# A change to a kernel

A Trainium2 kernel in Tile. Each change is traced through the code before it is run; then its result is given, and at the end why.

## The inputs

From the reference program:

~~~python
D_MODEL = 1024
BATCH = 1
SEQ = 2048
DEPTH = 1
HEAD_DIM = 64
N_HEADS = D_MODEL // HEAD_DIM
N_SB_HEADS = N_HEADS // 2
N_CA_HEADS = N_HEADS - N_SB_HEADS
D_SB = N_SB_HEADS * HEAD_DIM
D_CA = N_CA_HEADS * HEAD_DIM
D_IN = 3 * D_SB + 3 * D_CA
D_FF = 4 * D_MODEL
CHUNK = 64
LEFT_CHUNKS = 8
BAND = (LEFT_CHUNKS + 1) * CHUNK
REL_CLIP = 128
N_REL = 2 * REL_CLIP + 1
Q_BLOCK = 128
EPS = 1e-6
NEG_INF = -1e30
kernel_name = "hybrid_stickbreak_chunkrel_adaln_encoder"
_drawn_inputs = setup_inputs
def setup_inputs(seed: int = 0) -> dict:
    key = jax.random.key(seed)
    ks = jax.random.split(key, 16)
    f32 = jnp.float32
    x = jax.random.normal(ks[0], (BATCH, SEQ, D_MODEL), f32)
    c = jax.random.normal(ks[1], (BATCH, D_MODEL), f32)
    g_norm1 = 1.0 + 0.01 * jax.random.normal(ks[2], (DEPTH, D_MODEL), f32)
    w_in = jax.random.normal(ks[3], (DEPTH, D_MODEL, D_IN), f32) * D_MODEL ** -0.5
    g_q = 1.0 + 0.01 * jax.random.normal(ks[4], (DEPTH, HEAD_DIM), f32)
    g_k = 1.0 + 0.01 * jax.random.normal(ks[5], (DEPTH, HEAD_DIM), f32)
    rel_bias = 0.1 * jax.random.normal(ks[6], (DEPTH, N_CA_HEADS, N_REL), f32)
    w_o = jax.random.normal(ks[7], (DEPTH, D_MODEL, D_MODEL), f32) * D_MODEL ** -0.5
    g_norm2 = 1.0 + 0.01 * jax.random.normal(ks[8], (DEPTH, D_MODEL), f32)
    w1 = jax.random.normal(ks[9], (DEPTH, D_MODEL, D_FF), f32) * D_MODEL ** -0.5
    w2 = jax.random.normal(ks[10], (DEPTH, D_FF, D_MODEL), f32) * D_FF ** -0.5
    w_ada = jax.random.normal(ks[11], (DEPTH, D_MODEL, 6 * D_MODEL), f32) * (0.5 * D_MODEL ** -0.5)
    b_ada = 0.01 * jax.random.normal(ks[12], (DEPTH, 6 * D_MODEL), f32)
    return {"x": x, "c": c, "g_norm1": g_norm1, "w_in": w_in, "g_q": g_q, "g_k": g_k,
            "rel_bias": rel_bias, "w_o": w_o, "g_norm2": g_norm2, "w1": w1, "w2": w2,
            "w_ada": w_ada, "b_ada": b_ada}
def setup_inputs(seed=0):
    import zlib
    import numpy as np
    out = dict(_drawn_inputs(seed))
    spreads = {}
    factors = {'g_norm1': 8.0, 'g_q': 8.0, 'g_k': 8.0, 'rel_bias': 8.0, 'g_norm2': 8.0, 'b_ada': 3.443}
    for name, (base, spread) in spreads.items():
        noise = np.random.default_rng([zlib.crc32(name.encode()), seed]).standard_normal(out[name].shape)
        drawn = base * np.exp(spread * noise) if base else spread * noise
        out[name] = __import__('jax').numpy.asarray(drawn.astype(out[name].dtype))
    for name, factor in factors.items():
        out[name] = (out[name] * factor).astype(out[name].dtype)
    return out
~~~

## The kernel

This version passes the check below. Parts that the changes do not touch are left out, as marked.

~~~python
from contextlib import ExitStack
from itertools import product
import concourse.bass as bass
import concourse.tile as tile
from concourse import mybir
from concourse.masks import make_identity
from concourse._compat import with_exitstack
F32 = mybir.dt.float32
F32R = mybir.dt.float32r
BF16 = mybir.dt.bfloat16
AF = mybir.ActivationFunctionType
ALU = mybir.AluOpType
# ... lines 13 to 21 left out
KT = D // P
# ... lines 23 to 37 left out
        pl, tag, bufs = self.homes.pop(0)
        self.homes.append((pl, tag, bufs))
        return pl.tile(shape, dtype, tag=tag, name=name, bufs=bufs)
class Later:
    def __init__(self):
        self.jobs = []
    def add(self, ticks, job):
        self.jobs.append([ticks, job])
    def tick(self):
        for j in self.jobs:
            j[0] -= 1
        now = [j for j in self.jobs if j[0] <= 0]
        self.jobs = [j for j in self.jobs if j[0] > 0]
        for j in now:
            j[1]()
    def flush(self):
        while self.jobs:
            self.jobs.pop(0)[1]()
@with_exitstack
def encoder_kernel(ctx, tc, xT, c, g1, g2, w_in, w_rest, gqk, bias, w_o, w1, w2, w_ada, b_ada, out):
    nc = tc.nc
    act, dve, pool, sp = nc.scalar, nc.vector, nc.gpsimd, nc.sync
# ... lines 60 to 63 left out
    dram = ctx.enter_context(tc.tile_pool(name="dram", bufs=1, space=DRAM))
# ... lines 65 to 75 left out
        return {i: dram.tile(shape, F32, name=name + "_".join(map(str, i))) for i in product(*map(range, counts))}
# ... lines 77 to 102 left out
    small = {t: [cols[:, 8 * (4 * i + j) : 8 * (4 * i + j) + 1] for j in range(4)] for i, t in enumerate(("m0", "m1", "l", "r"))}
# ... lines 104 to 106 left out
    later = Later()
# ... lines 108 to 152 left out
        pr = pp.tile([P, TB], F32, tag="ps", name=f"pr{tg}")
# ... lines 154 to 156 left out
    def norm_apply(which, x, k, dst, pl, tg):
        j = 3 * which * KT + k
        a, b = aff[:, which, k : k + 1], mod[:, j : j + 1]
        hi, lo = dst[k][:, 0, :], dst[k][:, 1, :]
# ... lines 161 to 167 left out
    def store_qk(kind, ca, ps, st, pair, tb, g=None):
        if g is None:
# ... lines 170 to 173 left out
        at = (ca, tb, pair)
        sp.dma_start(scr_k[at].rearrange("l d t -> d l t") if kind else scr_q[at], st.bitcast(F32))
# ... lines 176 to 179 left out
    def load_residual(g, n, pl):
        xr = temp(f"xr{g}_{n}") if drain else pl.tile([P, TB], F32, tag="xr", name=f"xr{g}_{n}")
# ... lines 182 to 186 left out
    if True:
# ... lines 188 to 247 left out
        def pump():
            while coming and free[0]:
                weight_parts(*coming.pop(0))
        scales = []
        def scale_last():
            for x in scales:
                x[0] += 1
            while scales and scales[0][0] == 2:
# ... lines 256 to 258 left out
        def project(key, tb, ht, last):
# ... lines 260 to 280 left out
            for tt in range(4):
# ... lines 282 to 291 left out
                if kind == 2:
# ... lines 293 to 296 left out
                    for hf, sv in enumerate(svs):
# ... lines 298 to 322 left out
                if tt == 3:
# ... lines 324 to 328 left out
                    for n in range(4):
                        later.add(3 + n // 2, lambda n=n: turn(n))
                yield
        def prepare_wo(n):
            raw = stp.tile([P, KT, P], F32, tag="bg", name=f"wo{n}", bufs=2)
            sp.dma_start(raw, w_o[n])
            def rest():
                hi, lo = (stp.tile([P, KT, P], F32R, tag="st", name=f"wo{x}{n}") for x in "hl")
                split(hi, lo, raw)
                for l, w in enumerate((hi, lo)):
# ... lines 339 to 349 left out
        jobs = [(0, 3, 3), (0, 6, 3), (0, 6, 2), (2, 3, 2), (2, 2, 2), (0, 8, 3), (0, 8, 2), (2, 0, 2), (2, 1, 2)]
        jobs += [(0, p, t) for p in (4, 10) for t in (3, 2)]
        jobs += [(1, p, t) for p, t in ((6, 1), (6, 0), (8, 1), (8, 0), (4, 1))]
        keys = list(dict.fromkeys((f, p) for f, p, _ in jobs))
        loads = [(key, m) for key in keys for m in range(1 if key[1] < 4 else 2)]
        count = {key: 4 if key[1] < 4 else KT for key in keys}
        def load_raws(*q):
            while loads and len(raws) - sum(len(wts.get(k, ())) >= (4 if k[1] < 4 else 4 * m + 4) for k, m in raws) < 3:
                load_raw(*loads.pop(0), *q)
        def load_x(tb, q=None):
            xts[tb] = []
            for k in range(KT):
                xt = xp.tile([P, TB], F32, tag="xt", name=f"xt{tb}_{k}")
                (q or sp).dma_start(xt, xT[k * P : (k + 1) * P, tb * TB : (tb + 1) * TB])
                xts[tb].append(xt)
        def start_norm(tb, wait, more):
            tg = f"a{tb}"
            acc = norm_sums(np_, lambda k: xts[tb][k], tg)
            def second():
                dg = norm_rstd(np_, pq, acc, tg)
                def third():
                    r = norm_spread(pq, dg, tg)
                    for k, x in enumerate(xts[tb]):
# ... lines 373 to 396 left out
        load_x(3, osp)
# ... lines 398 to 456 left out
        for k in range(KT):
# ... lines 458 to 475 left out
            if k == KT - 3:
                load_raw(*loads.pop(0), osp)
                load_x(2, osp)
# ... lines 479 to 481 left out
            for m, p in enumerate(first):
# ... lines 483 to 490 left out
        sp = osp
        load_raws()
        for m, p in enumerate(first):
# ... lines 494 to 502 left out
        def hook(job, n):
            if (job, n) == ((0, 3, 3), 1):
# ... lines 505 to 508 left out
            if (job, n) == ((0, 6, 3), 2):
                norms.flush()
                end_norm(2, h_tile(2), 0, KT // 2)
            if (job, n) == ((0, 6, 3), 3):
                end_norm(2, hts[2], KT // 2, KT)
            if (job, n) == ((0, 6, 2), 1):
                load_x(1)
            if (job, n) == ((0, 4, 3), 0):
                start_norm(1, 5, 3)
            if (job, n) == ((0, 10, 2), 0):
                norms.flush()
                end_norm(1, h_tile(1))
                load_x(0)
                behind.add(2, lambda: start_norm(0, 3, 2))
            if (job, n) == ((1, 6, 1), 2):
                norms.flush()
                end_norm(0, h_tile(0), 0, KT // 2)
            if (job, n) == ((1, 6, 1), 3):
                end_norm(0, hts[0], KT // 2, KT)
            if (job, n) == ((1, 6, 0), 1):
                sp.dma_start(scr_h, whole[0].bitcast(F32))
        def run_job(n):
            nonlocal credit
            key, t = jobs[n][:2], jobs[n][2]
            last = n + 1 == len(jobs) or jobs[n + 1][:2] != key
            load_raws()
            if last and key != keys[-1]:
                after = keys[keys.index(key) + 1]
                coming.extend((after, m) for m in range(len(wts.get(after, ())), count[after]))
            bank = project(key, t, hts[t], last)
            for b in range(2 if key[1] < 4 else 4):
                hook(jobs[n], b)
# ... lines 541 to 543 left out
                later.tick()
                credit += (2.4 if key[0] else 1.65) if key[1] > 3 else 1.0 * key[0]
                while todo and credit > 0:
                    cost, job = todo.pop(0)
                    job()
# ... lines 549 to 552 left out
        for n in range(len(jobs) - 1):
            run_job(n)
        for _, job in todo:
            job()
# ... lines 557 to 561 left out
    if True:
# ... lines 563 to 568 left out
        sp = nc.sync
# ... lines 570 to 603 left out
            def add():
                pool.tensor_tensor(o[rows, :], o[rows, :], tmp[rows, :], op=ALU.add)
                if u.h % 2:
                    wait(6 if u.g == 3 else 2, lambda: keep(u, o))
            soon.append(add)
        def wait(steps, job):
            soon.append(job if steps == 1 else lambda: wait(steps - 1, job))
        def keep(u, o):
            os = op.tile([P, 2, TB], F32R, tag="os", name=f"os{u.nm}", bufs=1)
            split(os[:, 0, :], os[:, 1, :], o, pool)
            q = act if u is units[-1] else sp
# ... lines 615 to 650 left out
        class SB(Unit):
# ... lines 652 to 659 left out
            def load(self):
                if self.first:
                    pend["q"] = load_q(0, self.h, self.g)
                    pend["last"] = [None] * 4
                self.q = pend["q"]
                self.carry = pend["last"]
                self.k = self.shared("k", lambda: load_k(0, self.h, self.c, 1, f"{self.g}_{self.c}"))
            def load_values(self):
                self.v = self.shared("v", lambda: load_v(0, self.h, self.c, 1, f"{self.g}_{self.c}"))
            def shared(self, what, get):
                if self.g < 3:
                    pend[what] = get()
# ... lines 672 to 680 left out
            def soft1(self, qi):
# ... lines 682 to 690 left out
                op, begin = (ALU.max, masked[:, :n]) if self.diag else (ALU.add, zero.to_broadcast([P, n]))
                dve.tensor_tensor_scan(
                    pt[:, 1 : n + 1], z[:, :n], begin, 1.0 if self.diag else before, op0=ALU.mult, op1=op,
# ... lines 694 to 702 left out
        class CA(Unit):
# ... lines 704 to 710 left out
            def load(self):
                h, g, nk = self.h, self.g, self.nk
                self.q = load_q(1, h, g)
                if g == 3:
                    k, self.bt = pend["ca"]
                    self.k = k[:, TB:]
                    return
                self.k = load_k(1, h, g, nk // TB, f"{g}")
                self.bt = op.tile([P, WIN], F32, tag="bias", name=f"bias{h}_{g}", bufs=2)
                n = min(WIN, nk)
                sp.dma_start(self.bt[:, :n], scr_b[h,][:, :n])
                pend["ca"] = self.k, self.bt
# ... lines 723 to 785 left out
        class Filler:
            def __init__(self, make, *x):
                self.tiles, self.ws, self.loaders = [], [], []
                self.gen = make(self, *x)
                self.src = next(self.gen)
            def fetch(self, n):
                while len(self.tiles) < n:
                    pl = (hx2, hxp, hxp)[turn[0] % 3]
                    turn[0] += 1
                    for k in range(len(self.tiles), len(self.tiles) + KT // 2):
                        t = pl.tile([P, 2, TB], F32R, tag="hx", name=f"fx{turn[0]}_{k}")
                        sp.dma_start(t.bitcast(F32), self.src(k))
                        self.tiles.append(t)
            def ahead(self):
                if self.src:
                    self.fetch(KT // 2)
                self.load()
            def load(self):
                if self.loaders:
                    self.ws.append(self.loaders.pop(0)())
            def first(self):
                while self.loaders:
                    self.load()
                return self.ws
            def moving(self):
                if self.src:
                    self.fetch(KT)
                return self.tiles
        def fill_qkv(self, tb, ht, pieces):
            self.tiles = ht or []
# ... lines 816 to 836 left out
            banks = [(n, j) for n, piece in enumerate(pieces) for j in range(4 if piece in wide else 2)]
            plan = {}
            for n, piece in enumerate(pieces[1:], 1):
                at, old = banks.index((n, 0)) - 1, pieces[n - 1]
                if piece not in wide:
                    times = [(at, 0), (at, 4 if old not in wide else 6 if old == wide[0] else 2)]
                elif old not in wide:
                    times = [(at - 3 + i, 2) for i in range(4)] + [(at, 0), (at, 4)]
                else:
                    times = [(at, 0), (at, 4), (at, 5), (at, 6), (at, 7), (at, 6)]
                for t, job in zip(times, loads(piece)):
                    plan.setdefault(t, []).append((n, job))
# ... lines 849 to 854 left out
            for at, (n, j) in enumerate(banks):
                piece, w = pieces[n], parts[n]
                last = at + 1 == len(banks) or not banks[at + 1][1]
# ... lines 858 to 860 left out
                for k in range(KT):
                    for m, job in plan.pop((at, k), ()):
                        parts[m].update(job())
                    if at + 1 == len(banks) and k in (0, 4):
                        yield "ahead"
                    for i, (a, b) in enumerate(((0, 0), (0, 1), (1, 0))):
# ... lines 867 to 872 left out
                def keep():
# ... lines 874 to 876 left out
                    else:
# ... lines 878 to 881 left out
                        for hf, sv in enumerate(svs):
# ... lines 883 to 892 left out
        def outproj(self, g):
            def load(n):
                w = ring.tile([P, 2, KT, P], F32R, tag="r8", name=f"ow{g}_{n}")
                sp.dma_start(w.bitcast(F32), scr_wo[n,])
                return w
            self.loaders = [lambda n=n: load(n) for n in range(2)]
# ... lines 899 to 903 left out
            for n in range(KT):
# ... lines 905 to 907 left out
                if n + 2 < KT:
                    ws.append(load(n + 2))
# ... lines 910 to 915 left out
                for k in range(KT):
                    for i, (l, m) in enumerate(((0, 0), (0, 1), (1, 0))):
# ... lines 918 to 922 left out
        def finish_row(g, n, ps, xr):
# ... lines 924 to 934 left out
            def add(sq):
                pool.tensor_tensor(rows[g], rows[g], sq, op=ALU.add)
                if n == KT - 1:
                    later.add(3, second)
            def second():
                pv = norm_columns(dense, rows[g], f"m{g}")
                def powers():
                    y = norm_powers(op, pv, f"m{g}")
                    later.add(2, lambda: spread(y))
                later.add(1, powers)
            def spread(y):
                dg = norm_diagonal(op, y, f"m{g}")
                later.add(2, lambda: third(dg))
            def third(dg):
# ... lines 949 to 951 left out
                later.add(1, lambda: dve.tensor_copy(rows[g], pr))
# ... lines 953 to 956 left out
        STEPS = 4
# ... lines 958 to 970 left out
        def fill(part, more=0):
# ... lines 972 to 975 left out
            while credit >= 1 and filler and not rest:
                got = next(filler[0].gen, None)
                if got is None:
# ... lines 979 to 990 left out
        def force(f):
# ... lines 992 to 994 left out
            return None if got is None else callable(got)
        def load(u):
            need = (10,) if u.ca else (2, 3, 0, 1) + ((4,) if u.g == 0 else ())
            if u.g < 2:
                while not all((p, u.g) in have for p in need):
                    for job in soon:
                        job()
                    soon.clear()
                    force(filler[0])
            u.load()
# ... lines 1005 to 1008 left out
        for u in units[:AHEAD]:
            load(u)
        for _ in range(2):
            filler[0].load()
        run_job(len(jobs) - 1)
        units[0].scores(0)
        later.flush()
# ... lines 1016 to 1031 left out
        steps = [(u, st) for u in units for st in range(STEPS)]
        turns = {STEPS * n: 4 if u.ca else 8 for n, u in enumerate(units) if n and u.ca != units[n - 1].ca}
        for i in range(len(steps) + LAG):
            if i % STEPS == 0:
                if i // STEPS + AHEAD < len(units):
                    load(units[i // STEPS + AHEAD])
# ... lines 1038 to 1040 left out
            front, fs = steps[i] if i < len(steps) else (None, 0)
            back, bs = steps[i - LAG] if i >= LAG else (None, 0)
# ... lines 1043 to 1045 left out
            if back is not None:
# ... lines 1047 to 1050 left out
            if front is not None:
                front.soft1(fs)
            while first:
# ... lines 1054 to 1057 left out
            if front is not None:
                front.soft2(fs)
            for job in done:
                job()
            while len(late) > AVLAG:
                value(*late.pop(0))
            if i + 1 < len(steps):
                u, st = steps[i + 1]
                u.scores(st)
            fill(front.weight if front else 0.6, turns.get(i, 0))
            later.tick()
        for u, j in late:
            value(u, j)
        while soon:
            soon.pop(0)()
        later.flush()
    sp = osp
    drain.append(True)
    ph.close()
    NP = DFF // P // 2
    HK = KT // 2
# ... lines 1079 to 1084 stand in the diff
    scr_t = {(i, pr): dram.tile([P, HP, CN], F32, name=f"scr_t{i}_{pr}") for i in DOUBLE for pr in (3, 5, 6, 7)}
    scr_hid = scratch("scr_hid", [P, 2, TB], 2, 8, NP // 2)
    scr_s = scratch("scr_s", [P, 2, TB], 7, NP // 2)
    pm = ctx.enter_context(ExitStack())
    if True:
        opp = pm.enter_context(tc.tile_pool(name="opp", bufs=8, side="right"))
        tp = pm.enter_context(tc.tile_pool(name="tp", bufs=7, side="right"))
        spare = pm.enter_context(tc.tile_pool(name="spare", bufs=1, side="right"))
        accp = pm.enter_context(tc.tile_pool(name="accp", bufs=12, side="right"))
        hop = {k: pm.enter_context(tc.tile_pool(name=f"hop{k}", bufs=1, side="right")) for k in range(2)}
        np2 = pm.enter_context(tc.tile_pool(name="np2", bufs=2, side="right"))
        pp = Banks(zb, zb, ab, db, zb, zb, ab, db)
        fresh, seeded = Banks(zb, zb, db), Banks(ab)
        def operand(src, nm, eng=None, dst=None):
            o = opp.tile([P, 2, TB], F32R, tag="op", name=f"op{nm}") if dst is None else dst
            split(o[:, 0, :], o[:, 1, :], src, eng)
            return o
# ... lines 1102 to 1105 left out
        def column_sum(eng, out, a, b, op):
            eng.tensor_tensor(out, a, b, op=op)
            return out
        def temp(nm):
            return tp.tile([P, TB], F32, tag="t", name=f"t{nm}")
        def kept(nm):
            return accp.tile([P, TB], F32, tag="c", name=f"c{nm}")
        def bank(nm, banks=pp):
            return banks.tile([P, TB], F32, tag="ps", name=f"ps{nm}")
        steps, jobs = [], {}
        def at(n, job):
            jobs.setdefault(n, []).append(job)
        hops = {}
        def norm2(tb, step):
            acc = rp.tile([P, TB], F32, tag="r", name=f"r{tb}")
            xs = {}
            def load(k):
                xs[k] = temp(f"xn{tb}_{k}")
                sp.dma_start(xs[k], scr_x[tb, k])
            def add(k):
                x = xs.pop(k)
                act.activation(x if k else acc, x, AF.Square)
                if k:
                    dve.tensor_tensor(acc, acc, x, op=ALU.add)
            def second():
# ... lines 1131 to 1137 left out
                later.add(6, third)
            for k in range(KT):
                at(step + 3 * k, lambda k=k: load(k))
                at(step + 3 * k + 4, lambda k=k: add(k))
            at(step + 3 * KT + 4, lambda: later.add(3, second))
        def right_blocks(mb, k, home):
            y = {}
            tiles = [(nm, 2 * mb + tb, k + HK * kk) for nm, tb, kk in (("11", 1, 0), ("12", 0, 0), ("21", 1, 1), ("22", 0, 1))]
            def load():
                for nm, tb, kk in tiles:
                    y[nm] = home(f"y{mb}_{k}_{nm}")
                    sp.dma_start(y[nm], scr_x[tb, kk])
# ... lines 1150 to 1154 left out
            def less(nm, a, b):
                column_sum(dve, y[nm], y[a], y[b], ALU.subtract)
            def multiply():
                for nm, tb, kk in tiles:
                    dve.tensor_tensor(y[nm], y[nm], rows[tb], op=ALU.mult)
            def shift():
                for nm, tb, kk in tiles:
# ... lines 1162 to 1164 left out
            def scale():
                multiply()
                shift()
                begin()
            def begin():
# ... lines 1170 to 1173 left out
                low(1, "11")
                low(3, "22")
                less("11", "12", "11")
                high(5, "11")
                low(2, "21")
                less("12", "22", "12")
                high(7, "12")
            def rest():
                low(5, "11")
                less("22", "22", "11")
                high(6, "22")
                low(7, "12")
                less("21", "21", "22")
                high(4, "21")
                low(6, "22")
                low(4, "21")
# ... lines 1190 to 1195 stand in the diff
                pass
        class First(Step):
            pair, others = {}, {}
            def __init__(self, mb, j, i):
# ... lines 1200 to 1210 stand in the diff
                    t = raw_pair([P, 2, KT, P], F32, f"w1_{self.mb}_{j}")
                    for s in range(2):
                        d[s] = t[:, s]
                        sp.dma_start(d[s], w1[2 * j + s])
                        d[f"{s + 1}1"] = d[s][:, 0:HK, :].rearrange("p k f -> p (k f)")
                        d[f"{s + 1}2"] = d[s][:, HK:KT, :].rearrange("p k f -> p (k f)")
                return d
            def fetch(self, m=None):
# ... lines 1219 to 1225 stand in the diff
                home = HOME[i]
                if i in (1, 5):
                    d["ps", i] = bank(nm, fresh)
                ps, begun = d["ps", home], i not in (1, 5)
                for k in range(HK):
                    ks = slice(k * P, (k + 1) * P)
                    h = hops[i, k]
                    mm3(
                        ps, self.w[:, 0, ks], self.w[:, 1, ks], h[:, 0, :], h[:, 1, :],
                        k == 0 and not begun, k == HK - 1, begun,
                    )
                if i == 1:
                    d["ps", 6] = bank(f"{nm}_s", seeded)
                    act.copy(d["ps", 6], ps)
                if i in (5, 6):
                    d["p", i] = kept(f"p{nm}")
                    act.copy(d["p", i], ps)
                if i == 3:
                    d["c12"] = self.hidden(column_sum(dve, d["p", 6], ps, d["p", 6], ALU.add))
                if i == 7:
                    d["c22"] = self.hidden(column_sum(dve, d["p", 5], ps, d["p", 5], ALU.add), 3)
                if i == 2:
                    c11 = self.hidden(kept(f"y{nm}"), 1, ps)
                    def rest():
                        c12, c22 = d["c12"], d["c22"]
                        t1 = column_sum(dve, kept(f"a{nm}"), c12, c11, ALU.subtract)
                        self.keep(5, t1)
                        d["t2"] = column_sum(dve, kept(f"b{nm}"), c22, t1, ALU.subtract)
                        self.keep(6, d["t2"])
                        self.keep(7, column_sum(dve, c12, c22, c12, ALU.subtract))
                    later.add(3, rest)
                if i == 4:
                    c21 = self.hidden(kept(f"z{nm}"), 2, ps)
                    def end():
                        self.keep(4, column_sum(dve, kept(f"e{nm}"), c21, d["t2"], ALU.subtract))
                        del First.pair[self.mb, self.j]
                    later.add(3, end)
            def hidden(self, c, i=None, src=None):
                if src is not None:
                    act.activation(c, src, AF.Relu)
                def square():
                    if src is None:
                        act.activation(c, c, AF.Relu)
                    act.activation(c, c, AF.Square)
                    if i:
                        later.add(2, lambda: self.keep(i, c))
                later.add(2, square)
                return c
            def keep(self, i, src):
                dst = scr_hid[self.mb, i, self.j // 2][:, self.j % 2, :]
                o = First.others.pop((self.mb, self.j, i), None)
                if o is None:
                    sp.dma_start(dst, src)
                    return
                column_sum(dve, o, src, o, ALU.subtract)
                later.add(2, lambda: sp.dma_start(dst, o))
            def other(self, i):
                o = First.others[self.mb, self.j, i] = temp(f"o{self.nm}_{i}")
                sp.dma_start(o, scr_hid[1, i, self.j // 2][:, self.j % 2, :])
        def second_sums(j, step):
            t = []
            def load():
                t.append(raw_pair([P, 2, 2, TB], F32, f"w2s_{j}"))
                for s in range(2):
                    sp.dma_start(t[0][:, s].rearrange("p r n -> p (r n)"), w2[2 * j + s])
# ... lines 1291 to 1302 stand in the diff
            def __init__(self, mb, i, j):
                self.mb, self.i, self.j, self.nm = mb, i, j, f"{mb}_{i}_{j}"
            def load(self):
                mb, i, j = self.mb, self.i, self.j
                t = raw_pair([P, 2, 2, TB], F32, f"hw{self.nm}")
                h, w = t[:, 0], t[:, 1]
                sp.dma_start(h, scr_hid[mb, i, j // 2])
                if i in (1, 2, 4):
                    r, s = {1: (0, 0), 2: (0, 1), 4: (1, 1)}[i]
                    for q in range(2):
                        sp.dma_start(w[:, q, :], w2[2 * (j + q) + s][:, r * TB : (r + 1) * TB])
                else:
                    sp.dma_start(w, scr_s[i - 1 if i < 7 else 0, j // 2])
                Second.raws[mb, i, j // 2] = h, w
            def prepare(self):
                mb, i, j = self.mb, self.i, self.j
                h, w = Second.raws[mb, i, j // 2]
                self.h = operand(h[:, j % 2, :], f"h{self.nm}")
                self.w = operand(w[:, j % 2, :], f"v{self.nm}")
# ... lines 1322 to 1334 left out
            def out(self, n, ps):
                mb, i, d = self.mb, self.i, Second.whole
                if i == 1:
                    d["s", n] = kept(f"s{self.nm}_{n}")
                    act.copy(d["s", n], ps)
                if i == 6:
                    column_sum(dve, d["s", n], ps, d["s", n], ALU.add)
                if i == 5:
                    column_sum(dve, d["s", n], ps, d["s", n], ALU.add)
# ... lines 1344 to 1348 left out
        def update(mb, r, odd, loads, adds, home=None, last=False):
            xs = {}
            def fetch(n):
                xs[n] = x = (home or temp)(f"xu{mb}_{r}{odd}_{n}")
                sp.dma_start(x, scr_x[2 * mb + odd, HK * r + n])
            def add(n):
                x, row = xs[n], HK * r + n
                weigh(x, Second.whole["s", n], row)
                dst = rows_of(out, mb, row, odd) if last else scr_x[2 * mb + odd, row]
                later.add(3, lambda: sp.dma_start(dst, x))
            for n in range(HK):
                at(loads[n], lambda n=n: fetch(n))
                at(adds[n], lambda n=n: add(n))
        def plain(mb, i):
            f = len(steps)
            steps.extend(Second(mb, i, j) for j in range(NP))
# ... lines 1365 to 1378 left out
                else:
                    update(mb, 0, 0, spread(11, 12, 13, 14), spread(16, 17, 18, 19))
                    update(mb, 1, 0, spread(15, 16, 17, 21), spread(20, 21, 22, 25), None, True)
            return f
        def outer_sums(i, m, step):
            t = []
            def load():
                t.append(raw_pair([P, 2, 2, TB], F32, f"wt{i}_{m}"))
                for a in range(2):
                    if i in (3, 7):
                        sp.dma_start(t[0][:, a], scr_s[i - 1 if i < 7 else 0, HP // 2 * a + m])
                        continue
                    r, s = {2: (0, 1), 4: (1, 1)}[i]
                    j = HP * a + 2 * m
                    for q in range(2):
                        sp.dma_start(t[0][:, a, q, :], w2[2 * (j + q) + s][:, r * TB : (r + 1) * TB])
# ... lines 1395 to 1401 stand in the diff
            for n, x in enumerate(todo):
                at(step + n, lambda x=x: sums(*x))
        class Outer(Step):
            raws, banks, outs = {}, {}, {}
            def __init__(self, i, q, k):
                self.i, self.q, self.pr, self.k = i, q, OUTER[q], k
                self.nm = f"{i}_{self.pr}_{k}"
                self.tiles, self.frees = 2 - k % 2, 1 + k % 2
            def load(self):
                i, pr = self.i, self.pr
                t = Outer.raws[i, pr] = raw_pair([P, HP, CN], F32, f"l{self.nm}")
                if (i, pr) in scr_t:
                    sp.dma_start(t, scr_t[i, pr])
                    return
                a, h = {1: (0, 0), 2: (1, 0), 4: (1, 1)}[pr]
                if i in (3, 7):
                    for m in range(HP // 2):
                        src = scr_s[i - 1 if i < 7 else 0, HP // 2 * a + m]
                        sp.dma_start(t[:, 2 * m : 2 * m + 2], src[:, :, h * CN : (h + 1) * CN])
                    return
                r, s = {2: (0, 1), 4: (1, 1)}[i]
                src = w2.rearrange("(j s) p d -> s p j d", s=2)[s]
                sp.dma_start(t, src[:, HP * a : HP * (a + 1), r * TB + h * CN : r * TB + (h + 1) * CN])
            def prepare(self):
                i, k = self.i, self.k
                self.r = operand(halves[self.pr, k // 2][:, k % 2, :], f"r{self.nm}")
                if k % 2 == 0:
                    o = Outer.l = opp.tile([P, 2, 2, CN], F32R, tag="op", name=f"ol{self.nm}")
                    split(o[:, 0], o[:, 1], Outer.raws[i, self.pr][:, k : k + 2, :])
                self.l = Outer.l
            def run(self):
                pr, k = self.pr, self.k
                home = HOME[pr]
                for n in range(2):
                    if k == 0 and pr in (1, 5):
                        Outer.banks[pr, n] = bank(f"{self.nm}_{n}", fresh)
                    ps = Outer.banks[home, n]
                    ns = slice(n * P, (n + 1) * P)
                    begun = pr not in (1, 5)
                    mm3(
                        ps, self.l[:, 0, k % 2, ns], self.l[:, 1, k % 2, ns], self.r[:, 0, :], self.r[:, 1, :],
                        k == 0 and not begun, k == HP - 1, begun,
                    )
                if k == HP - 1:
                    for n in range(2):
                        self.end(n)
            def end(self, n):
# ... lines 1449 to 1452 left out
                for b, done in {5: (("22", 0),), 6: (("12", 0),), 3: (("12", 1),), 7: (("22", 1),), 2: (("11", 1),), 4: (("21", 1),)}.get(pr, ()):
                    for x, mb, row, odd, last in Outer.outs[b, n]:
                        weigh(x, ps, row)
                        if done:
                            dst = rows_of(out, mb, row, odd) if last else scr_x[2 * mb + odd, row]
                            later.add(2, lambda dst=dst, x=x: sp.dma_start(dst, x))
            def load_x(self, b):
                home = kept if self.i == 7 and b in ("22", "11") else temp
                for n in range(2):
                    Outer.outs[b, n] = []
                    for r, odd in {2: ((0, 1),), 3: ((0, 0),), 4: ((1, 1),), 7: ((1, 1), (1, 0))}[self.i]:
                        mb, row = 2 - int(b[1]), HK * r + 2 * (int(b[0]) - 1) + n
                        x = home(f"xo{self.i}_{b}_{n}{odd}")
                        sp.dma_start(x, scr_x[2 * mb + odd, row])
                        Outer.outs[b, n].append((x, mb, row, odd, self.i != 7 or (mb and not odd)))
        halves = {}
        def half(i, pr, g):
            mb, a = {1: (1, 0), 5: (0, 0), 3: (0, 1), 2: (1, 1)}[pr]
            t = halves[pr, g] = hop[g].tile([P, 2, TB], F32, tag=f"h{pr}_{g}", name=f"r{i}_{pr}_{g}")
            sp.dma_start(t, scr_hid[mb, i, HP // 2 * a + g])
        def half_sum(i, pr, g):
            x, y = {6: (3, 5), 7: (6, 1), 4: (2, 6)}[pr]
            t = hop[g].tile([P, 2, TB], F32, tag=f"h{pr}_{g}", name=f"r{i}_{pr}_{g}")
            column_sum(dve, t, halves[x, g], halves[y, g], ALU.subtract)
            halves[pr, g] = t
        def outer(i, plan):
            f = len(steps)
            steps.extend(Outer(i, q, k) for q in range(7) for k in range(HP))
            for g in range(HP // 2):
                for pr, (begin, gap) in plan["load"].items():
                    at(begin + gap * g, lambda pr=pr, g=g: half(i, pr, g))
                for pr, (begin, gap) in plan["sum"].items():
                    at(begin + gap * g, lambda pr=pr, g=g: half_sum(i, pr, g))
            for q in range(7):
# ... lines 1487 to 1493 stand in the diff
            def __init__(self, g, n, at):
                self.g, self.n = g, n
                self.tiles = 0 if at else KT
                self.frees = KT if at == KT - 1 else 0
            def fetch(self, *ks):
                for k in range(*ks):
                    m = Mixed.parts[k] = opp.tile([P, 2, TB], F32R, tag="op", name=f"opm{self.g}_{k}")
                    sp.dma_start(m.bitcast(F32), scr_m[self.g, k])
            def load(self):
                g, n = self.g, self.n
                self.w = resident.pop(n, None)
                if self.w is None:
                    self.w = ring.tile([P, 2, KT, P], F32R, tag="r8", name=f"wo{g}_{n}")
                    sp.dma_start(self.w.bitcast(F32), scr_wo[n,])
            def load_row(self):
                g, n = self.g, self.n
                self.xr = kept(f"xr{g}_{n}")
                sp.dma_start(self.xr, xT[n * P : (n + 1) * P, g * TB : (g + 1) * TB])
            def run(self):
                g, n = self.g, self.n
                w = self.w
                ps = bank(f"o{g}_{n}")
                for k in range(KT):
                    m = Mixed.parts[k]
                    mm3(ps, w[:, 0, k, :], w[:, 1, k, :], m[:, 0, :], m[:, 1, :], k == 0, k == KT - 1)
                self.then()
                residual(g, n, ps, self.xr)
                later.add(2, stores.pop())
        LEFT = 3
# ... lines 1523 to 1529 stand in the diff
            steps += [First(mb, j, i) for j in range(NP) for i in OUTER]
            end = len(steps)
            for j in range(NP):
                f = steps[begin + 7 * j]
                if mb:
                    second_sums(j, begin + 7 * j + 2)
                else:
                    outer_sums(DOUBLE[j // 4], j % 4, begin + 7 * j + 5)
                    if j < HP:
                        for i, n in ((3, 2), (2, 5), (7, 2), (4, 5)):
# ... lines 1540 to 1550 stand in the diff
                    begins = end + 1 + 10 * k
                    pieces = right_blocks(0, k, temp)
                    for n, m in ((0, 0), (4, 4), (5, 5), (6, 6), (7, 2), (9, 3)):
                        at(begins + n, pieces[m])
                for i in PLAIN:
                    plain(1, i)
                for n in range(end, len(steps), 2):
                    at(n - 7 - max(0, end + 4 - n) // 2, steps[n].load)
            else:
                at(begin - 8, steps[begin].load)
                at(begin - 6, steps[begin].fetch)
        def plain_loads(f, leads):
# ... lines 1563 to 1569 stand in the diff
        for i, p in ((7, 6), (2, 5), (3, None), (4, None)):
            f = outer(i, plan)
            e = len(steps)
            if p:
                plain_loads(plain(0, p), [12, 11, 11, 11, 9, 8])
            plan = {"load": {1: (f + 6, 2), 5: (f + 17, 2), 3: (f + 30, 2), 2: (f + 46, 2)}}
            plan["sum"] = {6: (e + 1 if i == 7 else f + 38, 2), 7: (e + 4, 2), 4: (e + 8, 2)}
        blocks = [right_blocks(1, k, kept if k else temp) for k in range(HK)]
        def some(k, *ns):
            for n in ns:
                blocks[k][n]()
        left = filler.pop(0)
        def row():
            while force(left) is False:
                pass
            while len(stores) > 2:
                stores.pop(0)()
            return force(left)
        steps[0].fetch(0, KT // 2)
# ... lines 1589 to 1591 left out
        steps[0].fetch(KT // 2, KT - 2)
        row()
        some(0, 1)
        steps[0].fetch(KT - 2, KT)
        row()
        some(0, 2)
        some(1, 0)
        while row() is not None:
            pass
        while stores:
            stores.pop(0)()
        hx.close()
        hop.update({k: pm.enter_context(tc.tile_pool(name=f"hop{k}", bufs=1)) for k in (2, 3)})
        for n in set(resident) - set(range(KT - LEFT, KT)):
            del resident[n]
        for m in range(LEFT):
            steps[m].load()
        pieces = ((0, 3), (1, 1)), ((1, 2), (2, 0)), ((1, 3), (2, 1)), ((2, 2), (3, 0)), ((2, 3), (3, 1)), ((3, 2),), ((3, 3),)
        for n, now in enumerate(pieces):
            for k, m in now:
                at(n, lambda k=k, m=m: some(k, m))
        ready, used = KT, 0
# ... lines 1614 to 1632 stand in the diff
        later.flush()
def _lay_out(i):
    import numpy as np
    rel = np.clip(np.arange(640)[None, :] - np.arange(P)[:, None], -128, 128) + 128
    col = lambda v: v.reshape(-1, P).T
    return {
        "xT": i["x"][0, ::-1].T,
        "c": i["c"][0],
        "g1": col(i["g_norm1"][0]),
        "g2": col(i["g_norm2"][0]),
        "w_in": i["w_in"][0][:, : 4 * CW].reshape(KT, P, 4, CW).transpose(2, 1, 0, 3),
        "w_rest": i["w_in"][0][:, 4 * CW :].reshape(KT, P, 4, TB).transpose(2, 1, 0, 3),
        "gqk": np.stack([np.concatenate([i[n][0]] * 2) for n in ("g_q", "g_k")], axis=1),
        "bias": i["rel_bias"][0][:, rel],
        "w_o": i["w_o"][0].reshape(KT, P, KT, P).transpose(2, 1, 0, 3),
        "w1": i["w1"][0].reshape(KT, P, DFF // P, P).transpose(2, 1, 0, 3),
# ... lines 1649 to 1668 left out
~~~

## The check

Each version is built for the chip and then run in the instruction-level simulator with its race detector on. The run must end, and the outputs must be finite and agree with the reference within bounds. A version can fail by a data race, a semaphore race, a deadlock, NaN or inf, wrong values, a read of memory that it has not written, or a refusal by the build. The simulator fills memory that was never written with NaN and refuses most reads of bytes that still belong to an earlier tile. Tile gives a tile its slot at its first write; tiles of one tag take their slots in the order in which the code first writes them, while other ready work may be reordered; a deadlock over slots is found when the kernel is built.

## Change 1, to the kernel above

~~~diff
--- before.py
+++ after.py
@@ -1079,6 +1079,7 @@
     PLAIN = (1, 6, 5)
     DOUBLE = (7, 2, 3, 4)
     OUTER = (1, 5, 6, 3, 7, 2, 4)
+    OUTER_NAME = {1: "11", 2: "12", 4: "22"}
     HOME = {1: 1, 2: 1, 5: 5, 3: 5, 6: 6, 7: 6, 4: 6}
     HP = NP // 2
     CN = TB // 2
@@ -1190,6 +1191,8 @@
             return load, scale, mixed, rest, multiply, shift, begin
         class Step:
             tiles = frees = 1
+            def ready(self):
+                return True
             def prepare(self):
                 pass
             def run(self):
@@ -1200,11 +1203,13 @@
                 self.mb, self.j, self.i, self.nm = mb, j, i, f"{mb}_{j}_{i}"
                 if mb and j == 0 and i in OUTER[:2]:
                     self.tiles = self.frees = 0
+            def ready(self):
+                return OUTER_NAME.get(self.i, self.i) in First.pair.get((self.mb, self.j), ())
             def prepare(self, home=None):
                 if (home is None) != (self.tiles > 0):
                     return
                 d, i = First.pair[self.mb, self.j], self.i
-                self.w = operand(d[{1: "11", 2: "12", 4: "22"}.get(i, i)], f"w{self.nm}", dst=home)
+                self.w = operand(d[OUTER_NAME.get(i, i)], f"w{self.nm}", dst=home)
             def load(self):
                 d, j = First.pair.setdefault((self.mb, self.j), {}), self.j
                 if not d:
@@ -1219,7 +1224,7 @@
                 d = self.load()
                 for n in range(4) if m is None else (m,):
                     pr, a, b, op = ((5, "21", "22", ALU.add), (6, 5, "11", ALU.subtract), (3, "12", 6, ALU.subtract), (7, "11", "21", ALU.subtract))[n]
-                    d[pr] = column_sum(pool if self.mb and self.j < 2 else dve, d["21"] if pr == 7 else temp(f"s{self.nm}_{pr}"), d[a], d[b], op)
+                    d[pr] = column_sum(dve, d["21"] if pr == 7 else temp(f"s{self.nm}_{pr}"), d[a], d[b], op)
                 return d
             def run(self):
                 d, i, nm = First.pair[self.mb, self.j], self.i, self.nm
@@ -1291,12 +1296,12 @@
             def out(i, dst, a, b, op):
                 tile = {nm: t[0][:, s, r, :] for nm, s, r in (("11", 0, 0), ("21", 0, 1), ("12", 1, 0), ("22", 1, 1))}
                 column_sum(dve, tile[dst], tile[a], tile[b], op)
-                sp.dma_start(scr_s[i - 1 if i < 7 else 0, j // 2][:, j % 2, :], tile[dst])
+                later.add(2, lambda: sp.dma_start(scr_s[i - 1 if i < 7 else 0, j // 2][:, j % 2, :], tile[dst]))
             at(step - (6 if j else 0), load)
             sums = ((5, "22", "21", "22", ALU.add), (7, "21", "11", "21", ALU.subtract))
             sums += ((6, "11", "22", "11", ALU.subtract), (3, "12", "12", "11", ALU.subtract))
             for n, x in enumerate(sums):
-                at(step + n + (0 if j else 4), lambda x=x: out(*x))
+                at(step + n + (0 if j else 3), lambda x=x: out(*x))
         class Second(Step):
             tiles = frees = 2
             banks, raws, whole = {}, {}, {}
@@ -1395,7 +1400,7 @@
             def sums(pr, dst, a, b, op):
                 v = {nm: t[0][:, h, :, c * CN : (c + 1) * CN] for nm, h, c in (("11", 0, 0), ("12", 1, 0), ("21", 0, 1), ("22", 1, 1))}
                 column_sum(dve, v[dst], v[a], v[b], op)
-                sp.dma_start(scr_t[i, pr][:, 2 * m : 2 * m + 2, :], v[dst])
+                later.add(2, lambda: sp.dma_start(scr_t[i, pr][:, 2 * m : 2 * m + 2, :], v[dst]))
             at(step - 6, load)
             todo = ((5, "22", "21", "22", ALU.add), (7, "21", "11", "21", ALU.subtract))
             todo += ((6, "11", "22", "11", ALU.subtract), (3, "12", "12", "11", ALU.subtract))
@@ -1487,7 +1492,7 @@
                 at(f + HP * q - 12, steps[f + HP * q].load)
             for pr, b in ((5, "22"), (6, "12"), (2, "11"), (4, "21")):
                 s = steps[f + HP * OUTER.index(pr)]
-                at(f + HP * OUTER.index(pr) + 1, lambda s=s, b=b: s.load_x(b))
+                at(f + HP * OUTER.index(pr) - 5, lambda s=s, b=b: s.load_x(b))
             return f
         class Mixed(Step):
             parts = {}
@@ -1523,7 +1528,7 @@
         steps += [Mixed(0, (KT - LEFT + n) % KT, n) for n in range(KT)]
         for n in range(KT):
             steps[n].then = lambda n=n: (
-                steps[n + LEFT].load() if n + LEFT < KT else steps[KT].fetch() if n + LEFT == KT else None
+                steps[n + LEFT].load() if n + LEFT < KT else steps[KT].load() if n + LEFT == KT else None
             )
         for mb in (1, 0):
             begin = len(steps)
@@ -1540,11 +1545,10 @@
                             at(begin + 7 * j + n, lambda i=i, f=f: f.other(i))
                 if j > mb:
                     at(begin + max(7 * j - 13, 2 if mb else -6), f.load)
+                if j > mb or mb and j:
                     for m in range(4):
-                        at(begin + 7 * j - 9 + (m if j > 1 else 0), lambda f=f, m=m: f.fetch(m))
+                        at(begin + (m + 1 if mb and j == 1 else 7 * j - 9 + (m if j > 1 else 0)), lambda f=f, m=m: f.fetch(m))
             if mb:
-                for m, n in enumerate((-1, -1, 1, 2)):
-                    at(begin + n, lambda m=m, f=steps[begin + 7]: f.fetch(m))
                 norm2(1, begin + 18)
                 norm2(0, begin + 48)
                 for k in range(HK):
@@ -1563,7 +1567,7 @@
             for m in range(0, NP, 2):
                 at(f + m - (leads.pop(0) if leads else 7), steps[f + m].load)
         f = plain(0, 1)
-        plain_loads(f, [])
+        plain_loads(f, [9])
         e = len(steps)
         plan = {"load": {1: (f - 5, 1), 5: (f - 1, 1), 3: (f + 4, 2), 2: (f + 18, 2)}}
         plan["sum"] = {6: (f + 9, 2), 7: (f + 13, 2), 4: (f + 44, 2)}
@@ -1614,19 +1618,22 @@
         ahead = iter(steps[1:])
         nxt = next(ahead)
         for n, s in enumerate(steps):
-            while nxt is not None and ready - used + nxt.tiles <= 8:
+            while nxt is not None and ready - used + nxt.tiles <= 8 and nxt.ready():
                 nxt.prepare()
                 ready += nxt.tiles
                 nxt = next(ahead, None)
             for m in (0, 1) if n == 0 else (n + 1,):
                 if m < KT:
                     steps[m].load_row()
+            for job in jobs.get(n, ()):
+                job()
             if n == KT - 1:
                 firsts = spare.tile([P, 2, 2, TB], F32R, tag="r8", name="opr")
-                for m in range(2):
-                    steps[KT + m].prepare(firsts[:, m])
-            for job in jobs.get(n, ()):
-                job()
+                steps[KT].prepare(firsts[:, 0])
+                steps[KT].fetch(0)
+                steps[KT + 1].prepare(firsts[:, 1])
+                for m in range(1, 4):
+                    steps[KT].fetch(m)
             s.run()
             used += s.frees
             later.tick()
~~~

### Trace

1. The diff, hunk by hunk.
 - `OUTER_NAME` names the operands "11", "12" and "22".
 - `Step.ready` and `First.ready` gate the prepare loop.
 - `First.prepare` uses the new table.
 - `First.fetch` always sums on `dve`.
 - `second_sums` defers each `scr_s` store by two ticks, and the j = 0 sums start at +3 instead of +4.
 - `outer_sums` defers each `scr_t` store by two ticks.
 - `load_x` moves from `f + HP*index + 1` to `- 5` (temps of tag "t", reads of `scr_x`).
 - `steps[KT].fetch()` in `then` becomes `load()`.
 - The fetches of pair (1,1) move to begin+1..+4.
 - `plain_loads(f, [9])` gives one load a longer lead.
 - In the main loop, jobs run before `firsts`, and the fetches of pair (1,0) are interleaved there.

2. Is every First operand present when it is prepared? KT = 8, so step 8 is First(1,0,1). Mixed step 5 calls `steps[8].load()`, which puts "11", "12", "21" and "22" in the pair. At n = 7, `prepare(firsts[:, 0])` reads "11" and `fetch(0)` writes d[5]. Next, `steps[9].prepare` reads d[5], and `fetch(1..3)` writes 6, 3 and 7. The loop's own `prepare()` of steps 8 and 9 returns at once, since `tiles` is 0. At n = 8, `ready - used` is 8 - 8 = 0, so steps 10 to 14 are prepared (6, 3, 7, "12", "22"). All exist.

3. Can the gate leave a step unprepared when it runs? Pair (1,1) starts at step 15. `fetch(0)` at n = 9 loads it and writes d[5]; 6, 3 and 7 follow at n = 10, 11 and 12. At the top of n = 10, steps 15 and 16 are prepared, and 17, 18 and 19 follow at n = 11, 12 and 13. For a middle pair, j = 5, `fetch(m)` sits at begin+26+m, while step begin+36 (operand 5) needs it by then at the latest. In the mb = 0 half the times are unchanged. The gate holds.

4. Does a deferred store read an overwritten tile? The destinations "22", "21", "11" and "12" are each written once per raw tile, and nothing sums into them again. `i`, `dst`, `tile` and `v` are locals of each call, so the lambdas bind correctly. Sums j = 15 in the mb = 1 half run at begin+109..112 and the last store is issued at the end of begin+113. The first reader of `scr_s` in `plain(1, 6)` is loaded near end+9, with end = begin+112. `scr_t` is read in `outer`, at least 12 steps after the half. These orders survive.

5. Raw slots: the outer raw of j is loaded at 7j-1, and its last store moves to the end of 7j+9. Three younger raws are allocated in between, at 7j+1, 7j+6 and 7j+8. The slot count of `raw_pair` is left out, so nothing is claimed beyond that.

6. The four sums of pairs (1,0) and (1,1) now run on `dve`, with SBUF fp32 operands. `tensor_tensor` there is legal, and every tile starts at partition 0.

7. Next is `load_x`. It reads `scr_x[2 * mb + odd, row]`. Who writes those rows last? In `outer(3)`, `{3: ((0, 0),)}` gives r = 0, odd = 0. For b = "22", mb = 0 and row = 2 + n, so it reads `scr_x[0, 2]` and `scr_x[0, 3]`. The loop `for i, p in ((7, 6), (2, 5), (3, None), ...)` puts `plain(0, 5)`, with NP = 16 steps, directly before `outer(3)`. With F the start of that plain, `outer(3)` starts at F+16.

8. The printed `else` branch in `plain` calls `update(mb, 0, 0, spread(11, 12, 13, 14), spread(16, 17, 18, 19))`. It writes `scr_x[0, 0..3]`. The condition is left out. Does it belong to i = 5? The even blocks need the sum that includes product 5 (`if i == 5: column_sum(... d["s", n] ...)`), and that sum is complete only when step F+15 runs. The times 16..19 begin exactly after it. `outer(3)` writes `out` for this block with `last` true, so the plain's sum must come through `scr_x` before. `spread` itself is unseen; offsets from F fit both facts.

9. Times for rows 2 and 3. The adds are at F+18 and F+19. Each calls `later.add(3, lambda: sp.dma_start(dst, x))`, and the ticks come at the end of each step. Row 2 is therefore stored at the end of F+20, and row 3 at the end of F+21. Old `load_x("22")`: F+16+8+1 = F+25, after both stores. New: F+16+8-5 = F+19, before both.

10. Does Tile repair that? Its tracking keeps the order in which the code makes the accesses. The load comes first and the store second, so the store waits for the load (write after read). No race exists, and the load returns the older residual without the plain's sum. Those bytes were written earlier (the update itself fetches them at F+13 and F+14), so they are not NaN. At the end of product 3 or 7, `weigh(x, ps, row)` adds only the outer part and x is stored to `out`. The updated rows in `scr_x` are never used. The missing part is products 1, 6 and 5 over the whole hidden range for rows 2 and 3 of that token block, with inputs scaled to make the branch large.

11. Do the temps (7 slots) fail first? They are taken at F+11..17 (seven), then two by `load_x` at F+19. The eighth takes the row 0 slot, whose store was issued at the end of F+18. The ninth needs the row 1 slot, whose store is issued at the end of F+19, later on the same `sp` queue. That could be a cycle if the queue order were fixed. The store depends on nothing from that load, so the scheduler may place it first. A build-time deadlock is possible but not certain.

12. Other `load_x` calls. `outer(2)` reads odd-1 rows of r = 0 and `outer(4)` reads odd-1 rows of r = 1. The second set's last printed writer is `outer(7)`, whole blocks earlier. b = "12" reads mb = 1 rows, finished before. `plain_loads(f, [9])` reads `scr_hid`, whose exact timing rests on left-out lines; nothing printed breaks it.

13. Ranking: the stale read of `scr_x[0, 2..3]` in `outer(3)` follows on every schedule, given offsets from F. The slot cycle of step 11 would come earlier, yet depends on the scheduler keeping program order on `sp`. The forecast is finite but wrong values, with deadlock second.

Verdict before the run: it gives wrong values (chance of passing: 14 in 100).

### Result

The version deadlocked.

~~~text
DeadlockException: Deadlock detected!
Tile txo3_22_10_26649 (needed by I-26650, InstDMACopy from kernel.py::33) is waiting for a slot of tag 't' of pool 'tp' (bufs=7); all of that tag's slots are held by txo3_22_00_26647, txu0_00_1_26514, txu0_00_2_26539, txu0_00_3_26556, txu0_10_0_26581, txu0_10_1_26607, txu0_10_2_26621.
If the tiles on a line above must be live at the same time, raise bufs= for their tag or give some of them another tag.
  line 1671, in kernel: with tile.TileContext(nc) as tc:
~~~

## Trying a fix

Step 11 holds: `txo3_22_10` waits on `tp` while `txu0_00_1` keeps the slot it needs. Steps 7 to 10 name the stale read behind the same lead. A repair must place only this load after the row 3 store, at F+22; other blocks can keep `- 5`.

~~~diff
--- before.py
+++ after.py
@@ -1493,5 +1493,5 @@
             for pr, b in ((5, "22"), (6, "12"), (2, "11"), (4, "21")):
                 s = steps[f + HP * OUTER.index(pr)]
-                at(f + HP * OUTER.index(pr) - 5, lambda s=s, b=b: s.load_x(b))
+                at(f + HP * OUTER.index(pr) - (2 if (i, b) == (3, "22") else 5), lambda s=s, b=b: s.load_x(b))
             return f
         class Mixed(Step):
~~~

The load moves to F+22, after the stores of rows 2 and 3 at the ends of F+20 and F+21. Four `txu0_10` tiles plus two new ones make six of seven slots, and the updated rows are read. The earlier `load_x` of `outer(7)` may fill `accp`: eight block tiles and four sums make exactly 12. A left-out user of that pool or of the raw slots is the remaining risk; a pass is likely. Chance of passing: 85 in 100.

The patched version passed the check.

The run confirms that with this load at F+22 the build finds slots and the values agree; the patched version was not run on a chip. The patch cures both the wait and the stale read. It gives up three steps of lead for one `load_x` call, which still comes three steps earlier than before the change. The other `- 5` leads passed only together with the rest. Which updates write the rows that those calls read rests partly on left-out lines of `plain`, so the pass, and not the print, clears them.

## Why change 1 failed

A rotating slot comes back only after its tile's last use, here a store. Here the load of `txo3_22_10` stood before that store in the code, on the same queue `sp`; that the store was held behind the blocked load is likely. Before the change, `+ 1` put the load at F+25, after seven stores. For values, a load returns what the writers before it in the code left.

The trace in hindsight. Step 11 counted the slots correctly, then let the cycle go with "The store depends on nothing from that load, so the scheduler may place it first", and step 13 ranked it second. That reordering was assumed, not shown. A deadlock over slots is also met at the build, before any value can be wrong.

Four smaller statements were false without changing the outcome. Step 1 calls the tiles of `load_x` temps of tag "t", but in `outer(7)` the tiles of "22" and "11" come from `kept`, in `accp`. Step 12 says that b = "12" reads mb = 1 rows, but `mb = 2 - int(b[1])` gives 0: in `outer(3)` it reads `scr_x[0, 0]` and `scr_x[0, 1]`, at F+16+16-5 = F+27, after their stores. Step 4 puts the sums of j = 15 at begin+109..112, but `second_sums(j, begin + 7 * j + 2)` puts them at begin+107..110, with the last store at the end of begin+111. Step 10 names product 3 or 7 for block "22", but the table in `end` weighs it at products 5 and 7.

The stale read of `scr_x[0, 2]` and `scr_x[0, 3]` in steps 9 and 10 was never run, since the failing version did not build. Its timing fits the holders that the build listed.

To carry over. When a load into a rotating tag is moved earlier, list the tiles that hold that tag's slots at its new place and check that the last use freeing each needed slot stands before the load in the code or can run without waiting for that load. Do not count on the scheduler to lift a later store on the same queue over it.
